# A change to a kernel

A Trainium2 kernel in Tile. Each change is traced through the code before it is run; then its result is given, and at the end why.

## The inputs

From the reference program:

~~~python
D_MODEL = 1024
BATCH = 1
SEQ = 512
DEPTH = 2
CHUNK = 64
N_MIXERS = 2
N_LAYERS_A = (DEPTH + N_MIXERS - 1) // N_MIXERS
N_LAYERS_B = DEPTH // N_MIXERS
CONV_A_WIDTH = 31
CONV_B_WIDTH = 3
N_GROUPS = 4
EXPERTS_PER_GROUP = 8
N_EXPERTS = N_GROUPS * EXPERTS_PER_GROUP
TOP_K = 2
D_EXPERT = D_MODEL // 2
ROUTE_BLOCK = 128
ALPHA = (2.0 * DEPTH) ** 0.25
BETA = (8.0 * DEPTH) ** -0.25
LN_EPS = 1e-5
kernel_name = "hybrid_conv_hmoe_deepnorm_adaln"
_drawn_inputs = setup_inputs
def setup_inputs(seed: int = 0) -> dict:
    key = jax.random.key(seed)
    ks = jax.random.split(key, 26)
    D, F = D_MODEL, D_EXPERT
    nrm = lambda k, shape, s: jax.random.normal(k, shape, jnp.float32) * s
    return {
        "x": nrm(ks[0], (BATCH, SEQ, D), 1.0),
        "c": nrm(ks[1], (BATCH, D), 1.0),
        "ada_w": nrm(ks[2], (DEPTH, D, 6 * D), 0.5 * D ** -0.5),
        "ada_b": nrm(ks[3], (DEPTH, 6 * D), 0.01),
        "a_w_in": nrm(ks[4], (N_LAYERS_A, D, 2 * D), D ** -0.5),
        "a_b_in": nrm(ks[5], (N_LAYERS_A, 2 * D), 0.01),
        "a_w_dw": nrm(ks[6], (N_LAYERS_A, CONV_A_WIDTH, D), CONV_A_WIDTH ** -0.5),
        "a_b_dw": nrm(ks[7], (N_LAYERS_A, D), 0.01),
        "a_ln_g": 1.0 + nrm(ks[8], (N_LAYERS_A, D), 0.01),
        "a_ln_b": nrm(ks[9], (N_LAYERS_A, D), 0.01),
        "a_w_out": nrm(ks[10], (N_LAYERS_A, D, D), BETA * D ** -0.5),
        "a_b_out": nrm(ks[11], (N_LAYERS_A, D), 0.01),
        "b_w_in": nrm(ks[12], (N_LAYERS_B, D, 3 * D), D ** -0.5),
        "b_w_dw": nrm(ks[13], (N_LAYERS_B, CONV_B_WIDTH, D), CONV_B_WIDTH ** -0.5),
        "b_w_out": nrm(ks[14], (N_LAYERS_B, D, D), BETA * D ** -0.5),
        "mix_ln_g": 1.0 + nrm(ks[15], (DEPTH, D), 0.01),
        "mix_ln_b": nrm(ks[16], (DEPTH, D), 0.01),
        "ffn_ln_g": 1.0 + nrm(ks[17], (DEPTH, D), 0.01),
        "ffn_ln_b": nrm(ks[18], (DEPTH, D), 0.01),
        "r_w_group": nrm(ks[19], (DEPTH, D, N_GROUPS), D ** -0.5),
        "r_b_group": nrm(ks[20], (DEPTH, N_GROUPS), 0.01),
        "r_w_expert": nrm(ks[21], (DEPTH, D, N_EXPERTS), D ** -0.5),
        "r_b_expert": nrm(ks[22], (DEPTH, N_EXPERTS), 0.01),
        "e_w_gate": nrm(ks[23], (DEPTH, N_EXPERTS, D, F), D ** -0.5),
        "e_w_up": nrm(ks[24], (DEPTH, N_EXPERTS, D, F), D ** -0.5),
        "e_w_down": nrm(ks[25], (DEPTH, N_EXPERTS, F, D), BETA * F ** -0.5),
    }
def setup_inputs(seed=0):
    import zlib
    import numpy as np
    out = dict(_drawn_inputs(seed))
    spreads = {}
    factors = {'a_b_in': 7.358,
     'a_b_dw': 4.652,
     'a_ln_g': 5.368,
     'a_ln_b': 7.573,
     'a_b_out': 3.825,
     'mix_ln_b': 2.744,
     'ffn_ln_g': 2.949,
     'ffn_ln_b': 8.099,
     'r_b_group': 4.645,
     'r_b_expert': 6.759}
    for name, (base, spread) in spreads.items():
        noise = np.random.default_rng([zlib.crc32(name.encode()), seed]).standard_normal(out[name].shape)
        drawn = base * np.exp(spread * noise) if base else spread * noise
        out[name] = __import__('jax').numpy.asarray(drawn.astype(out[name].dtype))
    for name, factor in factors.items():
        out[name] = (out[name] * factor).astype(out[name].dtype)
    return out
~~~

## The kernel

This version passes the check below.

~~~python
from collections import deque
from contextlib import ExitStack
import concourse.bass as bass
import concourse.tile as tile
from concourse import mybir
from concourse._compat import with_exitstack
F32 = mybir.dt.float32
F32R = mybir.dt.float32r
BF = mybir.dt.bfloat16
I32 = mybir.dt.int32
AF = mybir.ActivationFunctionType
OP = mybir.AluOpType
AX = mybir.AxisListType
ET = mybir.EngineType
D = 1024
SEQ = 512
KD = 8
NQ = 4
DEPTH = 2
NE = 32
NG = 4
CAP = 64
TAPS = 31
ALPHA = (2.0 * DEPTH) ** 0.25
EPS = 1e-5
RING = 6
NW2 = 21
LAST = 3
BIG = 1e30
FAR = 4096.0
PASSES = ((2, 2), (1, 1, 1, 1), (4,), (2, 2), (4,), (2, 2), (3, 1), (2, 2), (2, 2), (4,), (2, 2), (4,), (2, 2),
          (3, 1), (2, 2), (1, 1, 1, 1))
NP = len(PASSES)
SLOTS = [n for p in PASSES for n in p]
FIRST = [sum(len(p) for p in PASSES[:g]) for g in range(NP)]
RANKS = [-2, -1] + [0] * (NE - 2)
for _r, _p in enumerate(sorted(range(2, NE), key=lambda p: (-SLOTS[p], p))):
    RANKS[_p] = _r
TAPS_PE = (0, 0, 0, 0, 0, 0, 2, 11)
TAPS_G = (11, 11, 11, 11, 9, 9, 9, 7)
@with_exitstack
def trunk_kernel(ctx: ExitStack, tc: tile.TileContext, x, c, ada_w, ada_b, a_w_in, a_b_in, a_w_dw, a_b_dw,
                 a_ln_g, a_ln_b, a_w_out, a_b_out, b_w_in, b_w_dw, b_w_out, mix_ln_g, mix_ln_b, ffn_ln_g,
                 ffn_ln_b, r_w_group, r_b_group, r_w_expert, r_b_expert, e_w_gate, e_w_up, e_w_down, out,
                 dbg=None, stop=None):
    nc = tc.nc
    sb = ctx.enter_context(tc.tile_pool(name="sb", bufs=1))
    pp = ctx.enter_context(tc.tile_pool(name="pp", bufs=1, space=bass.MemoryType.PSUM))
    ctx.enter_context(tc.manual_schedule())
    V, S, G, PE = nc.vector, nc.scalar, nc.gpsimd, nc.tensor
    def T(shape, dt, tag, bufs=1):
        return sb.tile(shape, dt, name=tag, tag=tag, bufs=bufs)
    def W(shape, dt=F32):
        return sb.tile(shape, dt, name="w2", tag="w2", bufs=NW2)
    def M(shape, dt=F32):
        return sb.tile(shape, dt, name="w4", tag="w4", bufs=4)
    PB = {"a": 4, "b": 2, "c": 2}
    def P(tag, shape=(128, 512)):
        return pp.tile(list(shape), F32, name="p" + tag, tag=tag, bufs=PB[tag])
    def bc(ap, shape):
        return ap.to_broadcast(shape)
    todo, have = deque(), deque()
    state = {"out": 0}
    ids = {}
    def pump(n=RING):
        while todo and state["out"] < n:
            have.append(todo.popleft()())
            state["out"] += 1
    def unit():
        return have.popleft()
    def done(n=1):
        state["out"] -= n
        pump()
    def R(shape):
        return sb.tile(shape, F32, name="ring", tag="ring", bufs=RING)
    def u_ada(i, r, kp):
        def f():
            t = R([128, 2, 2048])
            w = ada_w[i, kp * 256:(kp + 1) * 256, r * 2048:(r + 1) * 2048].rearrange("(k p) n -> p k n", p=128)
            for z in (slice(0, 1), slice(1, 2)) if (i, r, kp) == (0, 0, 3) else (slice(0, 2),):
                nc.sync.dma_start(t[:, z], w[:, z])
            return t
        return f
    def u_ain(q):
        def f():
            t = R([128, KD, 2, 256])
            for h in (1, 0):
                nc.sync.dma_start(t[:, :, h, :], a_w_in[0, :, h * D + q * 256:h * D + q * 256 + 256]
                                  .rearrange("(k p) n -> p k n", p=128))
            return t
        return f
    def u_bin(nb):
        def f():
            t = R([128, 3, KD, 128])
            for z, part in enumerate((1, 2, 0)):
                nc.sync.dma_start(t[:, z], b_w_in[0, :, part * D + nb * 128:part * D + nb * 128 + 128]
                                  .rearrange("(k p) n -> p k n", p=128))
            return t
        return f
    def u_out(w, h):
        def f():
            t = R([128, 4, D])
            nc.sync.dma_start(t, w[h * 512:(h + 1) * 512, :].rearrange("(k p) n -> p k n", p=128))
            return t
        return f
    def experts(i, g):
        if g == 0:
            return [slice(0, 1), slice(1, 2)]
        if (i, g) not in ids:
            ids[i, g] = [bass.ds(nc.values_load(ids[i][:1, p:p + 1], engines=[ET.SP], min_val=0, max_val=NE - 1), 1)
                         for p in range(FIRST[g], FIRST[g] + len(PASSES[g]))]
        return ids[i, g]
    def u_gu(i, g, u):
        def f():
            n = 4 // len(PASSES[g])
            t = R([128, 4 // n, n, 2, 512])
            for s, e in enumerate(experts(i, g)):
                for z, w in enumerate((e_w_gate, e_w_up)):
                    nc.sync.dma_start(t[:, s, :, z, :], w[i, e, u * n * 128:(u + 1) * n * 128, :]
                                      .rearrange("o (k p) n -> p (o k) n", p=128))
            return t
        return f
    def u_dn(i, g, u):
        def f():
            n = 4 // len(PASSES[g])
            t = R([128, 4 // n, n, D])
            for s, e in enumerate(experts(i, g)):
                nc.sync.dma_start(t[:, s], e_w_down[i, e, u * n * 128:(u + 1) * n * 128, :]
                                  .rearrange("o (k p) n -> p (o k) n", p=128))
            return t
        return f
    def q_ada(i, r):
        return [u_ada(i, r, kp) for kp in range(4)]
    todo += q_ada(0, 0) + [u_ain(0)] + q_ada(0, 1) + [u_ain(1)] + q_ada(0, 2) + [u_ain(2), u_ain(3)]
    for i in range(DEPTH):
        if i == 1:
            todo += q_ada(1, 2) + [u_bin(nb) for nb in range(KD)]
        else:
            todo.append(u_ada(1, 0, 0))
        todo += [u_out((a_w_out, b_w_out)[i][0], h) for h in range(2)]
        if i == 0:
            todo += q_ada(1, 0)[1:] + q_ada(1, 1)
        for g in range(NP):
            n = len(PASSES[g])
            todo += [u_gu(i, g, u) for u in range(2 * n)] + [u_dn(i, g, u) for u in range(n)]
    rows = [W([128, 128]) for _ in range(5)]
    RC = {}
    def prow(E, t, r, ap):
        n = ap.shape[0]
        E.dma_start(rows[t][r:r + n, :], ap)
        return r + n
    r = prow(nc.sync, 0, 0, c.rearrange("o (r p) -> (o r) p", p=128))
    prow(nc.sync, 0, r, ada_b.rearrange("l (r p) -> (l r) p", p=128))
    X = T([128, NQ, D], F32, "X")
    nc.sync.dma_start(X, x[0].rearrange("(q p) d -> p q d", p=128))
    pump(1)
    r = 0
    for name, ap in (("b_in", a_b_in), ("b_dw", a_b_dw), ("ln_g", a_ln_g), ("ln_b", a_ln_b), ("b_out", a_b_out),
                     ("mg", mix_ln_g), ("mb", mix_ln_b), ("fg", ffn_ln_g), ("fb", ffn_ln_b)):
        RC[name] = r
        r = prow(nc.sync, 1, r, ap.rearrange("l (r p) -> (l r) p", p=128))
        if name == "b_out":
            pump(2)
    n1 = r
    prow(nc.sync, 2, 0, a_w_dw[0, :16].rearrange("k (r p) -> (k r) p", p=128))
    prow(nc.sync, 3, 0, a_w_dw[0, 16:].rearrange("k (r p) -> (k r) p", p=128))
    prow(nc.sync, 4, 0, b_w_dw[0].rearrange("k (r p) -> (k r) p", p=128))
    pump()
    def half(q, h):
        return X[:, q, h * 512:(h + 1) * 512]
    def load_router(i):
        t = W([128, KD, NG + NE])
        S.dma_start(t[:, :, :NG], r_w_group[i].rearrange("(k p) n -> p k n", p=128))
        S.dma_start(t[:, :, NG:], r_w_expert[i].rearrange("(k p) n -> p k n", p=128))
        return t
    IOTA = dict(allow_small_or_imprecise_dtypes=True)
    jp = W([128, 128], I32)
    G.iota(jp, pattern=[[1, 128]], base=0, channel_multiplier=-1)
    ident = T([128, 128], F32, "ident")
    V.tensor_scalar(ident, jp, 0.0, None, op0=OP.is_equal)
    before = T([128, 128], BF, "before")
    V.tensor_scalar(before, jp, 0.0, None, op0=OP.is_gt)
    ones_b = T([128, 128], BF, "ones_b")
    V.memset(ones_b, 1.0)
    mw = W([128, 128])
    V.memset(mw, 1.0 / D)
    epst = T([128, 1], F32, "epst")
    V.memset(epst, EPS)
    U = T([128, KD * SEQ], F32, "RC")
    ut = [U[:, (nb % 4) * 544:(nb % 4) * 544 + TAPS - 1 + SEQ] for nb in range(KD)]
    for nb in range(4):
        G.memset(ut[nb][:, :TAPS - 1], 0.0)
    slot = T([128, 128], F32, "slot")
    G.iota(slot, pattern=[[1, 128]], base=0, channel_multiplier=0, **IOTA)
    rev = T([128, NE], F32, "rev")
    G.iota(rev, pattern=[[-1, NE]], base=NE, channel_multiplier=0, **IOTA)
    lim = T([1, 8], F32, "lim")
    G.iota(lim, pattern=[[CAP, 8]], base=0, channel_multiplier=0, **IOTA)
    ecol = T([NE, 4], F32, "ecol")
    G.iota(ecol[:, 0:1], pattern=[[0, 1]], base=0, channel_multiplier=1, **IOTA)
    V.tensor_scalar(ecol[:, 1:2], ecol[:, 0:1], -1.0, float(NE), op0=OP.mult, op1=OP.add)
    V.tensor_scalar(ecol[:, 2:3], ecol[:, 0:1], 2.0, None, op0=OP.is_ge)
    V.tensor_scalar(ecol[:, 3:4], ecol[:, 0:1], 2.0, 0.0, op0=OP.subtract, op1=OP.min)
    rank = T([NE, NE], BF, "rank")
    cap = T([1, NE], BF, "cap")
    for p in range(NE):
        G.memset(rank[:, p:p + 1], float(RANKS[p]))
        G.memset(cap[:, p:p + 1], 32.0 * SLOTS[p])
    side = {}
    for kind in set(PASSES):
        if len(kind) > 1:
            t = side[kind] = T([128, len(kind)], F32, "side%d" % (len(side),))
            V.memset(t, 0.0)
            o = 0
            for s, n in enumerate(kind):
                for _ in range(n):
                    V.memset(t[o:o + 32, s:s + 1], 1.0)
                    o += 32
    rb = T([128, DEPTH, NG + NE], F32, "rb")
    for i in range(DEPTH):
        G.dma_start(rb[:, i, :NG], bc(r_b_group[i:i + 1, :], [128, NG]))
        G.dma_start(rb[:, i, NG:], bc(r_b_expert[i:i + 1, :], [128, NE]))
    colA = T([128, 104], F32, "colA")
    colP = T([128, n1], F32, "colP")
    dwc = W([128, TAPS * 8])
    dwb = T([128, 24], F32, "dwb")
    def columns(t, n, dst):
        p = P("b")
        PE.transpose(p[:, :n], rows[t][:n, :], ident[:n, :n])
        V.tensor_copy(dst, p[:, :n])
    def pcol(name, j, n=1):
        return colP[:, RC[name] + j:RC[name] + j + n]
    columns(0, 104, colA)
    cact = T([128, KD], F32, "cact")
    S.activation(cact, colA[:, :KD], AF.Silu)
    cw = W([128, KD, 32])
    V.tensor_copy(cw, bc(cact[:, :, None], [128, KD, 32]))
    mods = [T([128, 48], F32, f"mods{i}") for i in range(DEPTH)]
    class Ada:
        def __init__(self, i, r, tag):
            self.i, self.r, self.tag, self.k, self.p = i, r, tag, 0, None
        def step(self, n=1):
            for _ in range(n):
                if self.p is None:
                    self.p = P(self.tag)
                w = unit()
                for kk in range(2):
                    for j in range(4):
                        PE.matmul(self.p[32 * j:32 * j + 32, :], cw[:, self.k, :], w[:, kk, j * 512:(j + 1) * 512],
                                  start=self.k == 0, stop=self.k == KD - 1)
                    self.k += 1
                done()
            return self
        def copy(self):
            self.s = W([128, 512])
            S.activation(self.s, self.p, AF.Copy)
            return self
        def finish(self):
            i, r, s = self.i, self.r, self.s
            q = P(self.tag)
            for b in range(4):
                PE.transpose(q[:, b * 128:(b + 1) * 128], s[:, b * 128:(b + 1) * 128], ident)
            o = r * 16
            V.tensor_add(mods[i][:, o:o + 16].rearrange("p (j b) -> p b j", b=4),
                         q.rearrange("p (b j r) -> p b j r", b=4, r=32)[:, :, :, 0],
                         colA[:, 8 + i * 48 + o:8 + i * 48 + o + 16].rearrange("p (j b) -> p b j", b=4))
            for v in (1, 2, 4, 5):
                if v // 2 == r:
                    V.tensor_scalar(mod(i, v), mod(i, v), 1.0, None, op0=OP.add)
    def mod(i, v):
        return mods[i][:, v * 8:v * 8 + 8]
    def affine(g, b, sc, sh):
        a = T([128, KD], F32, "affA", 2)
        o = T([128, KD], F32, "affB", 2)
        V.tensor_mul(a, g, sc)
        V.tensor_mul(o, b, sc)
        V.tensor_add(o, o, sh)
        return a, o
    def row(cols, scale=1.0, tag="b"):
        res = []
        for h in range(2):
            p = P(tag)
            for b in range(4):
                PE.transpose(p[:, b * 128:(b + 1) * 128], bc(cols[:, h * 4 + b:h * 4 + b + 1], [128, 128]), ident)
            res.append(W([128, 512]))
            S.activation(res[h], p, AF.Copy, scale=scale)
        return res
    def split(hi, lo, x, E=None):
        S.activation(hi, x, AF.Copy)
        (E or V).tensor_sub(lo, x, hi.bitcast(F32))
    def mm3(p, ah, al, bh, bl, start, stop):
        PE.matmul(p, ah, bh, start=start, stop=False)
        PE.matmul(p, ah, bl, start=False, stop=False)
        PE.matmul(p, al, bh, start=False, stop=stop)
    def stats(q):
        st = T([128, 2, 6], F32, "bst", 2)
        for h in range(2):
            V.bn_stats(st[:, h, :], half(q, h))
        mv = T([128, 4], F32, "mv", 2)
        V.bn_aggr(mv[:, 0:2], st)
        S.activation(mv[:, 2:3], mv[:, 1:2], AF.Sqrt, bias=epst, scale=1.0)
        V.reciprocal(mv[:, 2:3], mv[:, 2:3])
        V.tensor_scalar(mv[:, 3:4], mv[:, 0:1], mv[:, 2:3], -1.0, op0=OP.mult, op1=OP.mult)
        return mv
    def ln(q):
        mv = stats(q)
        for h in range(2):
            S.activation(half(q, h), half(q, h), AF.Identity, bias=mv[:, 3:4], scale=mv[:, 2:3])
    def to_channels(q, a, o):
        res = []
        for h in range(2):
            p = P("b", (128, 4, 128))
            t = W([128, 4, 128])
            for b in range(4):
                k = h * 4 + b
                PE.transpose(p[:, b, :], X[:, q, k * 128:(k + 1) * 128], ident)
            for b in range(4):
                k = h * 4 + b
                if b % 2:
                    S.activation(t[:, b, :], p[:, b, :], AF.Identity, bias=o[:, k:k + 1], scale=a[:, k:k + 1])
                else:
                    V.tensor_scalar(t[:, b, :], p[:, b, :], a[:, k:k + 1], o[:, k:k + 1], op0=OP.mult, op1=OP.add)
            res.append(t)
        return res
    def scale_rows(q, a, o):
        for h in range(2):
            G.tensor_mul(half(q, h), half(q, h), a[h])
            G.tensor_add(half(q, h), half(q, h), o[h])
    class Out:
        def __init__(self, grow):
            self.w, self.grow, self.ws, self.ready = [unit(), unit()], grow, {}, -1
        def fold(self, k):
            self.ws[k] = []
            for h in range(2):
                z = self.w[k // 4][:, k % 4, h * 512:(h + 1) * 512]
                G.tensor_mul(z, z, self.grow[h])
                hi = W([128, 512], F32R)
                S.activation(hi, z, AF.Copy)
                self.ws[k].append((hi, W([128, 512], F32R), z))
        def low(self, k):
            self.ready = k
            for hi, lo, z in self.ws[k]:
                V.tensor_sub(lo, z, hi.bitcast(F32))
            if k % 4 == 3:
                done()
        def run(self, uT, pre, uh, ul, rnd, flex, turn, logits):
            def u(k):
                pre(k)
                S.activation(uh[:, k, :], uT[k // 2][:, k % 2, :], AF.Copy)
            def u_low(k):
                V.tensor_sub(ul[:, k, :], uT[k // 2][:, k % 2, :], uh[:, k, :].bitcast(F32))
            def prod(k, q):
                qs = slice(q * 128, (q + 1) * 128)
                for h in range(2):
                    mm3(acc[q, h], uh[:, k, qs], ul[:, k, qs], *self.ws[k][h][:2], start=k == 0, stop=k == KD - 1)
            u(0)
            u_low(0)
            if rnd:
                self.low(0)
                self.fold(1)
            u(1)
            if rnd:
                rnd.copy().finish()
            acc = {(q, h): P("bcaa"[q]) for q in range(NQ) for h in range(2)}
            for k in range(KD):
                if k + 2 < KD:
                    self.fold(k + 2)
                    u(k + 2)
                if k + 1 < KD:
                    u_low(k + 1)
                    if k + 1 > self.ready:
                        self.low(k + 1)
                if k < KD - LAST:
                    for q in range(NQ):
                        prod(k, q)
            for q in range(NQ):
                if q == 3:
                    turn(0)
                for k in range(KD - LAST, KD):
                    prod(k, q)
                for h in range(2):
                    V.scalar_tensor_tensor(half(q, h), half(q, h), ALPHA, acc[q, h], op0=OP.mult, op1=OP.add)
                ln(q)
            for q in range(NQ):
                logits(q)
                if q < NQ - 1:
                    turn(q + 1)
                    if flex and q < 2:
                        flex.step()
    xT = [M([128, 2, SEQ]) for _ in range(4)]
    for k in range(KD):
        p = P("a")
        for q in range(NQ):
            PE.transpose(p[:, q * 128:(q + 1) * 128], X[:, q, k * 128:(k + 1) * 128], ident)
        if k % 2:
            S.activation(xT[k // 2][:, k % 2, :], p, AF.Copy)
        else:
            V.tensor_copy(xT[k // 2][:, k % 2, :], p)
    first = Ada(0, 0, "b").step(3)
    for t, n, dst in ((1, n1, colP), (2, 128, dwc[:, :128]), (3, 120, dwc[:, 128:]), (4, 24, dwb)):
        columns(t, n, dst)
    first.step().copy().finish()
    hT = T([128, KD, SEQ], F32, "RB")
    for k in range(KD):
        V.tensor_scalar(hT[:, k, :], xT[k // 2][:, k % 2, :], mod(0, 1)[:, k:k + 1], mod(0, 0)[:, k:k + 1],
                        op0=OP.mult, op1=OP.add)
    uT = [M([128, 2, SEQ]) for _ in range(4)]
    vt = [uT[k // 2][:, k % 2, :] for k in range(KD)]
    pm = P("c")
    def conv(nb):
        u = ut[nb]
        def src(j):
            return u[:, j:j + SEQ], dwc[:, j * 8 + nb:j * 8 + nb + 1]
        ne, ng = TAPS_PE[nb], TAPS_G[nb]
        vp = W([128, 512])
        for j in range(ng):
            a, wj = src(j)
            z = W([128, 512]) if j else vp
            S.activation(z, a, AF.Copy, scale=wj)
            if j:
                G.tensor_add(vp, vp, z)
        if ne:
            pe = P("a")
            for j in range(ne):
                PE.matmul(pe, diag[nb][j // 4][:, j % 4, :], src(ng + j)[0], start=j == 0, stop=j == ne - 1)
        acc = [P("b"), P("b")]
        for n, j in enumerate(range(ng + ne, TAPS)):
            a, wj = src(j)
            if n < 2:
                V.tensor_scalar(acc[n], a, wj, 0.0 if n else pcol("b_dw", nb), op0=OP.mult, op1=OP.add)
            else:
                V.scalar_tensor_tensor(acc[n % 2], a, wj, acc[n % 2], op0=OP.mult, op1=OP.add)
        if ne:
            V.tensor_add(vp, vp, acc[1])
            V.tensor_add(vt[nb], vp, acc[0])
            V.tensor_add(vt[nb], vt[nb], pe)
        else:
            V.tensor_add(vp, vp, acc[0])
            V.tensor_add(vt[nb], vp, acc[1])
    diag = {}
    def build_diag(nb):
        diag[nb] = [W([128, 4, 128]) for _ in range(0, TAPS_PE[nb], 4)]
        for j in range(TAPS_PE[nb]):
            t = TAPS_G[nb] + j
            S.activation(diag[nb][j // 4][:, j % 4, :], ident, AF.Copy, scale=dwc[:, t * 8 + nb:t * 8 + nb + 1])
    def conv_mean(nb):
        PE.matmul(pm, mw, vt[nb], start=nb == 0, stop=nb == KD - 1)
    rounds = {1: Ada(0, 1, "c"), 3: Ada(0, 2, "c")}
    w = None
    for nb in range(KD):
        if nb % 2 == 0:
            w = unit()
        s = slice((nb % 2) * 128, (nb % 2) * 128 + 128)
        pg, pa = P("a"), P("a")
        for p, h in ((pg, 1), (pa, 0)):
            for k in range(KD):
                PE.matmul(p, w[:, k, h, s], hT[:, k, :], start=k == 0, stop=k == KD - 1)
            if h and nb - 1 in rounds:
                rounds[nb - 1].finish()
        sg = W([128, 512])
        S.activation(sg, pg, AF.Sigmoid, bias=pcol("b_in", 8 + nb), scale=1.0)
        V.scalar_tensor_tensor(ut[nb][:, TAPS - 1:], pa, pcol("b_in", nb), sg, op0=OP.add, op1=OP.mult)
        if nb % 2 == 1:
            done()
        if nb >= 2:
            conv_mean(nb - 2)
        if nb == 5:
            build_diag(6)
            build_diag(7)
        conv(nb)
        if nb in rounds:
            rounds[nb].step(4).copy()
        if nb == 6:
            rnd = Ada(1, 0, "c").step()
        if nb == 3:
            grow = row(mod(0, 2), tag="a")
            gbc = T([128, KD], F32, "cact")
            V.scalar_tensor_tensor(gbc, pcol("b_out", 0, 8), 1.0 / ALPHA, mod(0, 2), op0=OP.mult, op1=OP.mult)
        if nb == 4:
            gb = row(gbc, tag="a")
        if nb >= 4:
            for h in range(2):
                G.tensor_add(half(nb - 4, h), half(nb - 4, h), gb[h])
    aff, off = affine(pcol("mg", 0, 8), pcol("mb", 0, 8), mod(0, 4), mod(0, 3))
    res = Out(grow)
    rw = load_router(0)
    res.fold(0)
    conv_mean(KD - 2)
    conv_mean(KD - 1)
    pv = P("a", (128, 128))
    pick = W([128, NQ, 128])
    G.memset(pick, 0.0)
    for q in range(NQ):
        G.memset(pick[32 * q:32 * q + 1, q, :], 1.0)
    for k in range(KD):
        V.tensor_sub(vt[k], vt[k], pm)
        sq = W([128, 512])
        S.activation(sq, vt[k], AF.Square)
        for q in range(NQ):
            PE.matmul(pv[32 * q:32 * q + 32, :], mw[:, 32 * q:32 * q + 32], sq[:, q * 128:(q + 1) * 128],
                      start=k == 0, stop=k == KD - 1)
    rs = W([128, 128])
    S.activation(rs, pv, AF.Sqrt, bias=epst, scale=1.0)
    V.reciprocal(rs, rs)
    pr = P("a")
    for q in range(NQ):
        PE.matmul(pr[:, q * 128:(q + 1) * 128], pick[:, q, :], rs, start=True, stop=True)
    rsb = W([128, 512])
    S.activation(rsb, pr, AF.Copy)
    rnd.step(3)
    def conv_norm(k):
        V.tensor_mul(vt[k], vt[k], rsb)
        S.activation(vt[k], vt[k], AF.Silu, bias=pcol("ln_b", k), scale=pcol("ln_g", k))
    pre = conv_norm
    for i in range(DEPTH):
        if i:
            aff, off = affine(pcol("mg", i * 8, 8), pcol("mb", i * 8, 8), mod(i, 4), mod(i, 3))
            rw = load_router(i)
        L = W([128, NQ, NG + NE])
        O = T([128, NQ, NE], BF, "r_O")
        r4 = T([128, 7, NQ], F32, "r_4")
        gm, m1, m2, gw, w1, rest, kk = [r4[:, n, :] for n in range(7)]
        nh, nl = T([128, KD, SEQ], F32R, "RB"), T([128, KD, SEQ], F32R, "RC")
        flex = Ada(1, 1, "a") if i == 0 else None
        def b4(ap, n):
            return bc(ap[:, :, None], [128, NQ, n])
        hr = {}
        def turn(q):
            hr[q] = to_channels(q, aff, off)
        def logits(q):
            p = P("c")
            for k in range(KD):
                PE.matmul(p[:, :NG + NE], hr[q][k // 4][:, k % 4, :], rw[:, k, :], start=k == 0, stop=k == KD - 1)
            V.tensor_add(L[:, q, :], p[:, :NG + NE], rb[:, i, :])
            qs = slice(q * 128, (q + 1) * 128)
            split(nh[:, :, qs], nl[:, :, qs], X[:, q, :].rearrange("p (k n) -> p k n", n=128), G)
        res.run(uT, pre, nh, nl, None if i else rnd, flex, turn, logits)
        o1, o2 = W([128, NQ, NE]), W([128, NQ, NE])
        def first_max(dst, m, src, n):
            V.tensor_reduce(m, src, axis=AX.X, op=OP.max)
            V.tensor_tensor(dst, src, b4(m, n), op=OP.is_equal)
            V.tensor_mul(dst, dst, bc(rev[:, None, NE - n:], [128, NQ, n]))
            V.tensor_reduce(kk, dst, axis=AX.X, op=OP.max)
            V.tensor_tensor(dst, dst, b4(kk, n), op=OP.is_equal)
        Lg, Le = L[:, :, :NG], L[:, :, NG:]
        Leg = Le.rearrange("p q (g e) -> p q g e", g=NG)
        go = T([128, NQ, NG], F32, "r_go")
        first_max(go, gm, Lg, NG)
        V.tensor_scalar(go, go, -1.0, BIG, op0=OP.add, op1=OP.mult)
        V.tensor_add(Leg, Leg, bc(go[:, :, :, None], [128, NQ, NG, NE // NG]))
        first_max(o1, m1, Le, NE)
        V.scalar_tensor_tensor(Le, o1, -BIG, Le, op0=OP.mult, op1=OP.add)
        first_max(o2, m2, Le, NE)
        V.tensor_add(O, o1, o2)
        arow = row(pcol("mg", i * 8, 8), ALPHA)
        brow = row(pcol("mb", i * 8, 8), ALPHA)
        GF = row(mod(i, 5))
        if flex:
            flex.step()
        cnt = P("b")
        for q in range(NQ):
            PE.matmul(cnt[:, :NE], ones_b, O[:, q, :], start=q == 0, stop=q == NQ - 1)
        cntc = P("b")
        for q in range(NQ):
            PE.matmul(cntc[:NE, :1], O[:, q, :], ones_b[:, :1], start=q == 0, stop=q == NQ - 1)
        pos = P("a", (128, NQ, 128))
        for q in range(NQ):
            for j in range(q):
                PE.matmul(pos[:, q, :NE], ones_b, O[:, j, :], start=j == 0, stop=False)
            PE.matmul(pos[:, q, :NE], before, O[:, q, :], start=q == 0, stop=True)
        if flex:
            flex.step().copy()
        rk = W([NE, 3, NE])
        kc = T([NE, 2], F32, "r_kc")
        V.memset(rk[:, 1, :], 1.0)
        V.scalar_tensor_tensor(rk[:, 0, :], cnt[:NE, :NE], 2.0 * NE, rev[:NE, :], op0=OP.mult, op1=OP.add)
        V.scalar_tensor_tensor(kc[:, 1:2], cntc[:NE, :1], 2.0 * NE, ecol[:, 1:2], op0=OP.mult, op1=OP.add)
        S.activation(kc[:, 0:1], cntc[:NE, :1], AF.Copy)
        VW = W([128, 2, NQ, NE])
        V.scalar_tensor_tensor(VW[:, 0], pos[:, :, :NE], FAR, O, op0=OP.add, op1=OP.mult)
        V.tensor_scalar(VW[:, 0], VW[:, 0], -FAR, None, op0=OP.add)
        V.scalar_tensor_tensor(rk[:, 2, 2:], rk[:, 0, 2:], kc[:, 1:2], rk[:, 1, 2:], op0=OP.is_gt, op1=OP.mult,
                               accum_out=kc[:, 1:2])
        V.tensor_scalar(kc[:, 1:2], kc[:, 1:2], ecol[:, 2:3], ecol[:, 3:4], op0=OP.mult, op1=OP.add)
        perm = rk[:, 0, :]
        V.tensor_scalar(perm, rank, kc[:, 1:2], None, op0=OP.is_equal)
        def by_place(z, tag):
            p = P("a")
            for q in range(NQ):
                PE.transpose(p[:NE, q * 128:(q + 1) * 128], VW[:, z, q, :], ident)
            t = W([NE, 512])
            S.activation(t, p[:NE, :], AF.Copy)
            p = P("a", (128, NQ, 128))
            for q in range(NQ):
                PE.matmul(p[:, q, :NE], t[:, q * 128:(q + 1) * 128], perm, start=True, stop=True)
            d = T([128, NQ, NE], F32, tag)
            V.tensor_copy(d, p[:, :, :NE])
            return d
        Vd = by_place(0, "Vd")
        pid = P("a")
        PE.matmul(pid[:1, :NE], ecol[:, 0:1], perm, start=True, stop=True)
        PE.matmul(pid[:1, NE:2 * NE], kc[:, 0:1], perm, start=True, stop=True)
        def hits(dst, e):
            V.tensor_tensor(dst, bc(slot[:, None, :dst.shape[2]], dst.shape), bc(e[:, :, None], dst.shape),
                            op=OP.is_equal)
        def onehot(Q):
            t = [W([128, 2, 256], F32R) for _ in range(2)]
            for h in range(2):
                o = 0
                for g in (2 * Q, 2 * Q + 1):
                    s = 0
                    while s < len(PASSES[g]):
                        n = PASSES[g].count(PASSES[g][s])
                        c = 32 * PASSES[g][s]
                        e = FIRST[g] + s
                        sh = [128, 2, n, c]
                        V.tensor_tensor(t[h][:, :, o:o + n * c].rearrange("p q (n c) -> p q n c", c=c),
                                        bc(slot[:, None, None, :c], sh), bc(Vd[:, 2 * h:2 * h + 2, e:e + n, None], sh),
                                        op=OP.is_equal)
                        s += n
                        o += n * c
            return t
        def gather(oh, dst, k0):
            p = P("c", (128, 2, 256))
            for k in (k0, k0 + 1):
                for q in range(NQ):
                    for z, src in enumerate((nh, nl)):
                        PE.matmul(p[:, k - k0], src[:, k, q * 128:(q + 1) * 128], oh[q // 2][:, q % 2, :],
                                  start=q == 0 and z == 0, stop=q == NQ - 1 and z == 1)
            k = k0
            S.activation(dst[k // 4][:, k % 4], p[:, 0], AF.Identity, bias=off[:, k:k + 1], scale=aff[:, k:k + 1])
            k = k0 + 1
            V.tensor_scalar(dst[k // 4][:, k % 4], p[:, 1], aff[:, k:k + 1], off[:, k:k + 1], op0=OP.mult, op1=OP.add)
        ohs = [onehot(0)]
        ids[i] = T([1, NE], I32, "ids")
        V.tensor_copy(ids[i], pid[:1, :NE])
        nbf = W([1, 2, NE, 8])
        V.tensor_tensor(nbf[:, 0], bc(lim[:, None, :], [1, NE, 8]), bc(cap[:, :, None], [1, NE, 8]), op=OP.add)
        V.tensor_tensor(nbf[:, 1], bc(pid[:1, NE:2 * NE, None], [1, NE, 8]), nbf[:, 0], op=OP.is_gt)
        xes = [[M([128, 4, 256]) for _ in range(2)]]
        for k in range(0, KD, 2):
            gather(ohs[0], xes[0], k)
        if flex:
            flex.finish()
        def weights_by_place():
            ge = T([128, NQ, NG], F32, "r_ge")
            V.tensor_sub(ge, Lg, b4(gm, NG))
            S.activation(ge, ge, AF.Exp)
            V.tensor_sub(m2, m2, m1)
            S.activation(m2, m2, AF.Exp)
            V.tensor_reduce(gw, ge, axis=AX.X, op=OP.add)
            V.reciprocal(gw, gw)
            V.tensor_scalar(w1, m2, 1.0, None, op0=OP.add)
            V.reciprocal(w1, w1)
            V.tensor_mul(w1, w1, gw)
            V.tensor_mul(m2, m2, w1)
            V.tensor_mul(o1, o1, b4(w1, NE))
            V.tensor_mul(o2, o2, b4(m2, NE))
            V.tensor_add(VW[:, 1], o1, o2)
            d = by_place(1, "Wd")
            nbs = W([1, NE + 1])
            V.tensor_reduce(nbs[:, :NE], nbf[:, 1], axis=AX.X, op=OP.add)
            V.tensor_reduce(nbs[:, NE:], nbs[:, :NE], axis=AX.X, op=OP.max)
            V.tensor_copy(nbi, nbs)
            ohs.append(onehot(1))
            return d
        nbi = T([1, NE + 1], I32, "nbi")
        for q in range(NQ):
            scale_rows(q, arow, brow)
        if dbg is not None and stop == f"mix{i}":
            nc.sync.dma_start(dbg.rearrange("(q p) d -> p q d", p=128), X)
            return
        def cmat(ohq, C=None):
            p = P("c")
            for q in range(NQ):
                PE.transpose(p[:, q * 128:(q + 1) * 128], ohq(q), ident)
            if C is None:
                C = W([128, 512], F32R)
            S.activation(C, p, AF.Copy)
            return C
        def slot_weights(ohq, e, kind):
            n = len(kind)
            p = P("c")
            for q in range(NQ):
                PE.matmul(p[:, :n], ohq(q), Wd[:, q, e:e + n], start=q == 0, stop=q == NQ - 1)
            w = T([128, 5], F32, "ws", 4)
            if n == 1:
                V.tensor_copy(w[:, 4:5], p[:, :1])
            else:
                V.scalar_tensor_tensor(w[:, :n], p[:, :n], 1.0, side[kind], op0=OP.mult, op1=OP.mult,
                                       accum_out=w[:, 4:5])
            return w[:, 4:5]
        def finish_rows(q):
            for h in range(2):
                V.tensor_mul(half(q, h), half(q, h), arow[h])
                G.tensor_add(half(q, h), half(q, h), brow[h])
            nc.sync.dma_start(out[0, q * 128:(q + 1) * 128, :], X[:, q, :])
        def add_out(q, d, p):
            V.tensor_add(half(q, d), half(q, d), p)
        def combine(pend, j):
            if pend is not None:
                C, ys = pend
                q, d = divmod(j, 2)
                p = P("b")
                for z in range(2):
                    PE.matmul(p, C[:, q * 128:(q + 1) * 128], ys[d][z], start=z == 0, stop=z == 1)
                add_out(q, d, p)
        def block(e, rest, eid, tiles):
            (C, yh, yl, oh), (xa, xb), ox, wt = tiles
            t = oh.rearrange("p (q c) -> p q c", q=NQ)
            for s in range(2):
                hits(t[:, :, s * CAP:(s + 1) * CAP], rest)
            w = slot_weights(lambda q: t[:, q, :].bitcast(F32), e, (4,))
            cmat(lambda q: t[:, q, :].bitcast(F32), C)
            for h, xt in enumerate((xa, xb)):
                p = P("c")
                for q in range(NQ):
                    for z, src in enumerate((nh, nl)):
                        PE.matmul(p.rearrange("p (k n) -> p k n", n=128), t[:, q, :],
                                  src[:, 4 * h:4 * h + 4, q * 128:(q + 1) * 128], start=q == 0 and z == 0,
                                  stop=q == NQ - 1 and z == 1)
                S.activation(xt, p, AF.Copy)
                p = P("c", (128, 4, 128))
                for b in range(4):
                    PE.transpose(p[:, b, :], xt[:, b * 128:(b + 1) * 128], ident)
                for b in range(4):
                    k = h * 4 + b
                    S.activation(ox[h][:, b], p[:, b, :], AF.Identity, bias=off[:, k:k + 1], scale=aff[:, k:k + 1])
            p = P("c")
            for k in range(KD):
                for z, src in enumerate((e_w_gate, e_w_up)):
                    S.dma_start(wt[:, z, :], src[i, eid, k * 128:(k + 1) * 128, :].rearrange("o p n -> p (o n)"))
                for f in range(2):
                    PE.matmul(p[f * 64:f * 64 + 64, :], ox[k // 4][:, k % 4, :CAP], wt[:, :, f * 256:(f + 1) * 256],
                              start=k == 0, stop=k == KD - 1)
            S.activation(xa[:, :256], p[:, :256], AF.Silu)
            V.tensor_mul(xa[:, :256], xa[:, :256], p[:, 256:])
            p = P("c")
            for b in range(2):
                PE.transpose(p[:, b * 128:(b + 1) * 128], xa[:, b * 128:(b + 1) * 128], ident)
            V.tensor_copy(xb[:, :256], p[:, :256])
            p = P("c")
            for f in range(4):
                o = f % 2 * 128 + f // 2 * 64
                S.dma_start(wt.rearrange("p a b -> p (a b)"),
                            e_w_down[i, eid, f * 128:(f + 1) * 128, :].rearrange("o p n -> p (o n)"))
                for d in range(2):
                    PE.matmul(p[d * 64:d * 64 + 64, :], xb[:, o:o + 64], wt[:, d, :], start=f == 0, stop=f == 3)
            for d in range(2):
                z = slice(d * 64, d * 64 + 64)
                V.scalar_tensor_tensor(xa[z], p[z], w[z], GF[d][z], op0=OP.mult, op1=OP.mult)
            split(yh, yl, xa)
            for q in range(NQ):
                for d in range(2):
                    p = P("b")
                    z = slice(d * 64, d * 64 + 64)
                    for j in range(2):
                        PE.matmul(p, C[z, q * 128:(q + 1) * 128], (yh, yl)[j][z], start=j == 0, stop=j == 1)
                    add_out(q, d, p)
        def blocks(j):
            return nc.values_load(nbi[:1, j:j + 1], min_val=0, max_val=SEQ // CAP)
        def beyond():
            most = blocks(NE)
            with tc.If(most > 0):
                tiles = ([W([128, 512], F32R) for _ in range(4)], [W([128, 512]) for _ in range(2)],
                         [W([128, 4, 128]) for _ in range(2)], M([128, 2, 512]))
                for e in range(NE):
                    n = blocks(e)
                    with tc.If(n > 0):
                        eid = bass.ds(nc.values_load(ids[i][:1, e:e + 1], engines=[ET.Activation], min_val=0,
                                                     max_val=NE - 1), 1)
                        V.tensor_scalar(rest, Vd[:, :, e], float(CAP - 32 * SLOTS[e]), None, op0=OP.add)
                        with tc.For_i(0, n):
                            V.tensor_scalar(rest, rest, -float(CAP), None, op0=OP.add)
                            block(e, rest, eid, tiles)
        pend = None
        for g, kind in enumerate(PASSES):
            Q, j = divmod(g, 2)
            ns = len(kind)
            per = 4 // ns
            cols, o = [], 0
            for n in kind:
                cols.append((32 * o, 32 * (o + n)))
                o += n
            ohq = lambda q: ohs[Q][q // 2][:, q % 2, j * 128:(j + 1) * 128].bitcast(F32)
            if g == NP - 1:
                beyond()
            pgu = [P("a"), P("a")]
            for k in range(KD):
                if k % per == 0:
                    w = unit()
                for z in range(2):
                    for s, (a, b) in enumerate(cols):
                        PE.matmul(pgu[z][a:b, :], xes[Q][k // 4][:, k % 4, j * 128 + a:j * 128 + b],
                                  w[:, s, k % per, z, :], start=k == 0, stop=k == KD - 1)
                if k % per == per - 1:
                    done()
                if k:
                    combine(pend, k - 1)
                if g == 0 and k == 2:
                    Wd = weights_by_place()
                if g == NP - 1 and k == 6:
                    arow, brow = row(pcol("fg", i * 8, 8)), row(pcol("fb", i * 8, 8))
                if k == 5:
                    ws = slot_weights(ohq, FIRST[g], kind)
                    C = cmat(ohq)
            hid = W([128, 512])
            S.activation(hid, pgu[0], AF.Silu)
            V.tensor_mul(hid, hid, pgu[1])
            combine(pend, 7)
            if Q + 1 < NP // 2:
                if j == 0:
                    xes.append([M([128, 4, 256]) for _ in range(2)])
                gather(ohs[Q + 1], xes[Q + 1], 4 * j)
            pt = P("c")
            for b in range(4):
                PE.transpose(pt[:, b * 128:(b + 1) * 128], hid[:, b * 128:(b + 1) * 128], ident)
            hT = W([128, 512])
            V.tensor_copy(hT, pt)
            if Q + 1 < NP // 2:
                gather(ohs[Q + 1], xes[Q + 1], 4 * j + 2)
            pd = [P("a"), P("a")]
            for f in range(4):
                if f % per == 0:
                    w = unit()
                for d in range(2):
                    for s, (a, b) in enumerate(cols):
                        PE.matmul(pd[d][a:b, :], hT[:, f * 128 + a:f * 128 + b],
                                  w[:, s, f % per, d * 512:(d + 1) * 512], start=f == 0, stop=f == 3)
                if f % per == per - 1:
                    done()
            ys = []
            for d in range(2):
                y = W([128, 512])
                V.scalar_tensor_tensor(y, pd[d], ws, GF[d], op0=OP.mult, op1=OP.mult)
                yh, yl = W([128, 512], F32R), W([128, 512], F32R)
                split(yh, yl, y)
                ys.append((yh, yl))
            pend = (C, ys)
            if j == 1 and Q + 2 < NP // 2:
                ohs.append(onehot(Q + 2))
        if dbg is not None and stop == f"moe{i}":
            for j in range(8):
                combine(pend, j)
            nc.sync.dma_start(dbg.rearrange("(q p) d -> p q d", p=128), X)
            return
        if i == DEPTH - 1:
            for q in range(NQ):
                for d in range(2):
                    combine(pend, 2 * q + d)
                ln(q)
                if q:
                    finish_rows(q - 1)
            finish_rows(NQ - 1)
            break
        aff, off = affine(pcol("fg", i * 8, 8), pcol("fb", i * 8, 8), mod(1, 1), mod(1, 0))
        hh = T([128, KD, SEQ], F32R, "RB")
        hl = T([128, KD, SEQ], F32R, "RC")
        uT = [M([128, 2, SEQ]) for _ in range(4)]
        rnd = Ada(1, 2, "c")
        def channels(q):
            qs = slice(q * 128, (q + 1) * 128)
            for h, t in enumerate(to_channels(q, aff, off)):
                split(hh[:, 4 * h:4 * h + 4, qs], hl[:, 4 * h:4 * h + 4, qs], t, G if h else V)
        for q in range(NQ):
            for d in range(2):
                combine(pend, 2 * q + d)
            ln(q)
            if q:
                channels(q - 1)
                rnd.step()
        channels(NQ - 1)
        for q in range(NQ):
            scale_rows(q, arow, brow)
        def weights(nb):
            w = unit()
            res = []
            for z in range(3):
                for h in range(2):
                    s = W([128, 4, 128], F32R), W([128, 4, 128], F32R)
                    split(*s, w[:, z, 4 * h:4 * h + 4, :])
                    res.append(s)
            done()
            return res
        rnd.step().copy()
        nxt = weights(0)
        for nb in range(KD):
            ws = nxt
            pw = [P("a") for _ in range(3)]
            for qs in (slice(0, 256), slice(256, 512)) if nb == 0 else (slice(0, 512),):
                for z in range(3):
                    for k in range(KD):
                        wh, wl = ws[2 * z + k // 4]
                        mm3(pw[z][:, qs], wh[:, k % 4, :], wl[:, k % 4, :], hh[:, k, qs], hl[:, k, qs], start=k == 0,
                            stop=k == KD - 1)
            if nb + 1 < KD:
                nxt = weights(nb + 1)
            if nb == 0:
                rnd.finish()
            if nb == 3:
                grow = row(mod(1, 2), tag="c")
            sg = W([128, 512])
            S.activation(sg, pw[0], AF.Copy)
            u = W([128, SEQ])
            V.tensor_mul(u, sg, pw[1])
            t = W([128, 512])
            V.tensor_scalar(t, u, dwb[:, 16 + nb:17 + nb], None, op0=OP.mult)
            for j in (1, 2):
                V.scalar_tensor_tensor(t[:, j:], u[:, :SEQ - j], dwb[:, (2 - j) * 8 + nb:(2 - j) * 8 + nb + 1], t[:, j:],
                                       op0=OP.mult, op1=OP.add)
            V.tensor_mul(uT[nb // 2][:, nb % 2, :], t, pw[2])
        res = Out(grow)
        for k in range(2):
            res.fold(k)
            res.low(k)
        pre = lambda k: None
_INS = ['x', 'c', 'ada_w', 'ada_b', 'a_w_in', 'a_b_in', 'a_w_dw', 'a_b_dw', 'a_ln_g', 'a_ln_b', 'a_w_out', 'a_b_out',
        'b_w_in', 'b_w_dw', 'b_w_out', 'mix_ln_g', 'mix_ln_b', 'ffn_ln_g', 'ffn_ln_b', 'r_w_group', 'r_b_group',
        'r_w_expert', 'r_b_expert', 'e_w_gate', 'e_w_up', 'e_w_down']
_OUTS = [((1, 512, 1024), 'float32')]
def kernel(**inputs):
    import numpy as _np
    import concourse.bacc as _bacc
    import concourse.tile as _tile
    from concourse import mybir as _mybir
    from concourse.bass_utils import run_bass_kernel_spmd as _run
    nc = _bacc.Bacc("TRN2", target_bir_lowering=False, num_devices=1)
    arrays, args = {}, []
    for name in _INS:
        a = _np.ascontiguousarray(inputs[name])
        arrays[f"in_{name}_dram"] = a
        args.append(nc.dram_tensor(f"in_{name}_dram", a.shape, _mybir.dt.from_np(a.dtype), kind="ExternalInput").ap())
    for i, (shape, dtype) in enumerate(_OUTS):
        dt = _mybir.dt.from_np(_np.dtype(dtype))
        args.append(nc.dram_tensor(f"out_{i}_dram", shape, dt, kind="ExternalOutput").ap())
    with _tile.TileContext(nc) as tc:
        trunk_kernel(tc, *args)
    r = _run(nc, [arrays], core_ids=[0])
    got = tuple(r.results[0][f"out_{i}_dram"] for i in range(len(_OUTS)))
    return got[0]
~~~

## The check

Each version is built for the chip and then run in the instruction-level simulator with its race detector on. The run must end, and the outputs must be finite and agree with the reference within bounds. A version can fail by a data race, a semaphore race, a deadlock, NaN or inf, wrong values, a read of memory that it has not written, or a refusal by the build. The simulator fills memory that was never written with NaN and refuses most reads of bytes that still belong to an earlier tile. Tile gives a tile its slot at its first write; tiles of one tag take their slots in the order in which the code first writes them, while other ready work may be reordered; a deadlock over slots is found when the kernel is built.

## Change 1, to the kernel above

~~~diff
--- before.py
+++ after.py
@@ -36,8 +36,8 @@
 RANKS = [-2, -1] + [0] * (NE - 2)
 for _r, _p in enumerate(sorted(range(2, NE), key=lambda p: (-SLOTS[p], p))):
     RANKS[_p] = _r
-TAPS_PE = (0, 0, 0, 0, 0, 0, 2, 11)
-TAPS_G = (11, 11, 11, 11, 9, 9, 9, 7)
+TAPS_PE = (0, 0, 0, 0, 0, 0, 0, 11)
+TAPS_G = (11, 11, 11, 11, 11, 11, 11, 8)
 @with_exitstack
 def trunk_kernel(ctx: ExitStack, tc: tile.TileContext, x, c, ada_w, ada_b, a_w_in, a_b_in, a_w_dw, a_b_dw,
                  a_ln_g, a_ln_b, a_w_out, a_b_out, b_w_in, b_w_dw, b_w_out, mix_ln_g, mix_ln_b, ffn_ln_g,
@@ -343,7 +343,7 @@
                 V.tensor_sub(lo, z, hi.bitcast(F32))
             if k % 4 == 3:
                 done()
-        def run(self, uT, pre, uh, ul, rnd, flex, turn, logits):
+        def run(self, uT, pre, uh, ul, extra, turn, logits):
             def u(k):
                 pre(k)
                 S.activation(uh[:, k, :], uT[k // 2][:, k % 2, :], AF.Copy)
@@ -355,12 +355,11 @@
                     mm3(acc[q, h], uh[:, k, qs], ul[:, k, qs], *self.ws[k][h][:2], start=k == 0, stop=k == KD - 1)
             u(0)
             u_low(0)
-            if rnd:
+            if extra:
                 self.low(0)
                 self.fold(1)
+                extra()
             u(1)
-            if rnd:
-                rnd.copy().finish()
             acc = {(q, h): P("bcaa"[q]) for q in range(NQ) for h in range(2)}
             for k in range(KD):
                 if k + 2 < KD:
@@ -382,11 +381,9 @@
                     V.scalar_tensor_tensor(half(q, h), half(q, h), ALPHA, acc[q, h], op0=OP.mult, op1=OP.add)
                 ln(q)
             for q in range(NQ):
-                logits(q)
                 if q < NQ - 1:
                     turn(q + 1)
-                    if flex and q < 2:
-                        flex.step()
+                logits(q)
     xT = [M([128, 2, SEQ]) for _ in range(4)]
     for k in range(KD):
         p = P("a")
@@ -478,9 +475,6 @@
             V.scalar_tensor_tensor(gbc, pcol("b_out", 0, 8), 1.0 / ALPHA, mod(0, 2), op0=OP.mult, op1=OP.mult)
         if nb == 4:
             gb = row(gbc, tag="a")
-        if nb >= 4:
-            for h in range(2):
-                G.tensor_add(half(nb - 4, h), half(nb - 4, h), gb[h])
     aff, off = affine(pcol("mg", 0, 8), pcol("mb", 0, 8), mod(0, 4), mod(0, 3))
     res = Out(grow)
     rw = load_router(0)
@@ -492,6 +486,8 @@
     G.memset(pick, 0.0)
     for q in range(NQ):
         G.memset(pick[32 * q:32 * q + 1, q, :], 1.0)
+    warm = T([128, 1], F32, "warm")
+    S.activation(warm, epst, AF.Sqrt)
     for k in range(KD):
         V.tensor_sub(vt[k], vt[k], pm)
         sq = W([128, 512])
@@ -501,13 +497,19 @@
                       start=k == 0, stop=k == KD - 1)
     rs = W([128, 128])
     S.activation(rs, pv, AF.Sqrt, bias=epst, scale=1.0)
+    S.activation(warm, epst, AF.Silu)
     V.reciprocal(rs, rs)
+    rnd.step()
     pr = P("a")
     for q in range(NQ):
         PE.matmul(pr[:, q * 128:(q + 1) * 128], pick[:, q, :], rs, start=True, stop=True)
     rsb = W([128, 512])
     S.activation(rsb, pr, AF.Copy)
-    rnd.step(3)
+    rnd.step(2)
+    def add_bias():
+        for q in range(NQ):
+            for h in range(2):
+                G.tensor_add(half(q, h), half(q, h), gb[h])
     def conv_norm(k):
         V.tensor_mul(vt[k], vt[k], rsb)
         S.activation(vt[k], vt[k], AF.Silu, bias=pcol("ln_b", k), scale=pcol("ln_g", k))
@@ -534,7 +536,7 @@
             V.tensor_add(L[:, q, :], p[:, :NG + NE], rb[:, i, :])
             qs = slice(q * 128, (q + 1) * 128)
             split(nh[:, :, qs], nl[:, :, qs], X[:, q, :].rearrange("p (k n) -> p k n", n=128), G)
-        res.run(uT, pre, nh, nl, None if i else rnd, flex, turn, logits)
+        res.run(uT, pre, nh, nl, None if i else add_bias, turn, logits)
         o1, o2 = W([128, NQ, NE]), W([128, NQ, NE])
         def first_max(dst, m, src, n):
             V.tensor_reduce(m, src, axis=AX.X, op=OP.max)
@@ -552,11 +554,8 @@
         V.scalar_tensor_tensor(Le, o1, -BIG, Le, op0=OP.mult, op1=OP.add)
         first_max(o2, m2, Le, NE)
         V.tensor_add(O, o1, o2)
-        arow = row(pcol("mg", i * 8, 8), ALPHA)
-        brow = row(pcol("mb", i * 8, 8), ALPHA)
-        GF = row(mod(i, 5))
         if flex:
-            flex.step()
+            flex.step(2)
         cnt = P("b")
         for q in range(NQ):
             PE.matmul(cnt[:, :NE], ones_b, O[:, q, :], start=q == 0, stop=q == NQ - 1)
@@ -569,7 +568,9 @@
                 PE.matmul(pos[:, q, :NE], ones_b, O[:, j, :], start=j == 0, stop=False)
             PE.matmul(pos[:, q, :NE], before, O[:, q, :], start=q == 0, stop=True)
         if flex:
-            flex.step().copy()
+            flex.step(2)
+            rnd.copy()
+            flex.copy()
         rk = W([NE, 3, NE])
         kc = T([NE, 2], F32, "r_kc")
         V.memset(rk[:, 1, :], 1.0)
@@ -641,6 +642,7 @@
         for k in range(0, KD, 2):
             gather(ohs[0], xes[0], k)
         if flex:
+            rnd.finish()
             flex.finish()
         def weights_by_place():
             ge = T([128, NQ, NG], F32, "r_ge")
@@ -665,11 +667,6 @@
             ohs.append(onehot(1))
             return d
         nbi = T([1, NE + 1], I32, "nbi")
-        for q in range(NQ):
-            scale_rows(q, arow, brow)
-        if dbg is not None and stop == f"mix{i}":
-            nc.sync.dma_start(dbg.rearrange("(q p) d -> p q d", p=128), X)
-            return
         def cmat(ohq, C=None):
             p = P("c")
             for q in range(NQ):
@@ -795,8 +792,17 @@
                                   w[:, s, k % per, z, :], start=k == 0, stop=k == KD - 1)
                 if k % per == per - 1:
                     done()
-                if k:
+                if g == 1:
+                    if k == 0:
+                        arow, brow = row(pcol("mg", i * 8, 8), ALPHA), row(pcol("mb", i * 8, 8), ALPHA)
+                        for q in range(NQ):
+                            scale_rows(q, arow, brow)
+                    for item in {3: (0,), 4: (1, 2), 5: (3, 4), 6: (5, 6)}.get(k, ()):
+                        combine(pend, item)
+                elif k:
                     combine(pend, k - 1)
+                if g == 0 and k == 6:
+                    GF = row(mod(i, 5))
                 if g == 0 and k == 2:
                     Wd = weights_by_place()
                 if g == NP - 1 and k == 6:
~~~

### Trace

1. The hunks in order.
- `TAPS_PE`/`TAPS_G`: channel block 6 loses its TensorE taps, blocks 4 to 6 get 11 ScalarE/GpSimd taps, and block 7 gets 8 plus 11.
- `run`: `rnd`/`flex` become `extra`. The line `rnd.copy().finish()` before `acc` is gone, and `logits(q)` now follows `turn(q + 1)`.
- Conv loop: the `gb` adds into `X` are removed there; `add_bias` makes them later on GpSimd.
- `warm`: a new [128, 1] SBUF tile written by two ScalarE activations.
- `rnd.step(3)` is split into 1 + 2 around `pr`.
- Routing: `arow`, `brow`, `GF` leave this place, and flex steps become 2 + 2. `rnd.copy()` sits beside `flex.copy()` after `pos`, and `rnd.finish()` beside `flex.finish()`.
- `scale_rows` and the `mix` debug dump are removed before the expert loop.
- Expert loop: `GF` at g = 0, k = 6; `arow`, `brow` and `scale_rows` at g = 1, k = 0; combines at g = 1 regrouped.

2. Tap counts. For nb = 6, `ne` = 0 and `ng` = 11, so DVE takes j = 11..30, and the `else` branch adds both accumulators. `build_diag(6)` makes an empty list that nothing reads. For nb = 7, ScalarE/GpSimd take j = 0..7, TensorE takes 8..18 and DVE takes 19..30: 8 + 11 + 12 = 31. The diagonals use `t = TAPS_G[nb] + j` = 8..18, in three tiles, agreeing with `src(ng + j)`. Every tap is used once.

3. Is the bias added before `X` is used? `add_bias` runs inside `run`, ahead of the first `scalar_tensor_tensor(half(q, h), ... ALPHA, acc ...)`. The earlier reader of `X`, the transposes into `xT`, comes before it in code. `gb` is two W tiles from nb = 4 and has no other reader. Both operands are SBUF, so GpSimd may take them. Closed by the `extra()` line, which precedes `acc`.

4. Space for `warm`. The large tags are w2 21 × 2048 = 43008, w4 4 × 4096 = 16384, ring 6 × 16384 = 98304, and X, RB, RC 3 × 16384 = 49152. Together they make 206845 or so; added exactly, 206848 bytes. The small constants and routing tiles (ident, before, ones_b, slot, rev, rb, colA, colP, mods, r_O, Vd, Wd, ids, nbi, ws and the rest) add to 5664 bytes, or about 5952 with each rounded up to 32 bytes. That is about 212800 of about 208 KiB (the Trainium skill's SBUF page gives 224 KiB less 16 KiB of scratch). The four bytes of `warm`, 32 when padded, still fit. Its reads are of `epst`, written by `V.memset(epst, EPS)`.

5. Ring order. The queue holds ada(1,0) unit 0, the two `u_out`, ada(1,0) units 1..3, ada(1,1) units 0..3, then experts. The consumers are `rnd` one step at nb = 6, `Out(grow)` two units, `rnd` 1 + 2 steps, flex 2 + 2. The match holds unit for unit.

6. PSUM tag "c" has two slots. Who holds them when `acc` is first written? `pm = P("c")` is first written by `conv_mean(0)` at nb = 2 and last read by `V.tensor_sub(vt[k], vt[k], pm)` at k = 7. `rounds[1]` and `rounds[3]` are copied at nb = 1 and 3, with `finish` tiles done at nb = 2 and 4. At nb = 6, `rnd = Ada(1, 0, "c").step()` first writes `rnd.p`, so it takes the other slot beside `pm`. The later steps write the same `self.p`. Its only reader is `copy`: `S.activation(self.s, self.p, AF.Copy)`.

7. Where is that reader now? Formerly it preceded `acc` inside `run`. Now it is `rnd.copy()` after the second `flex.step(2)`, which follows `res.run(...)`, `first_max`, `cnt`, `cntc` and `pos`. So `rnd.p` is live throughout `run`.

8. Run the first accumulation trip, k = 0. `acc = {(q, h): P("bcaa"[q]) ...}` gives q = 0 two "b" tiles, q = 1 two "c" tiles, and q = 2, 3 four "a" tiles. `prod(0, 0)` writes both "b" tiles. `prod(0, 1)`, h = 0, takes the "c" slot that `pm` left. For h = 1 the first matmul of `acc[1, 1]` needs a second "c" slot; one is `acc[1, 0]`, the other is `rnd.p`. `acc[1, 0]` is released only after its `scalar_tensor_tensor` read, which follows all its k products, queued on TensorE behind this one. So the matmul waits for `rnd.copy()`.

9. Could `rnd.copy()` be taken early, since its matmuls are complete? The kernel enters `manual_schedule()`, and ScalarE is strict FIFO per the Trainium skill's TensorE page. Ahead of the copy on ScalarE are the `ln(q)` activations for q = 1, which need `acc[1, 1]`. Even with reordering allowed, the destination `self.s = W([128, 512])` is a w2 tile, and w2 tiles are first written in code order. Ahead of it stand `L` and the `hr[q]` tiles of `turn`; `hr[1]` comes from `X` rows 1 after their residual add from `acc[1, 1]`. The copy waits on `acc[1, 1]` by that path too, so with TensorE's order fixed by `manual_schedule()` the cycle closes: `acc[1, 1]` → slot of `rnd.p` → `rnd.copy()` → work that needs `acc[1, 1]`.

10. Flex is tag "a", first written after `run`, when the four "a" accumulators are read by the residual adds. It holds one slot of four through `pos` and `by_place`, and is copied beside `rnd`. No cycle appears there.

11. The expert loop. At g = 1 the combines are item 0 at k = 3, items 1–2 at 4, 3–4 at 5, 5–6 at 6, and item 7 after the `hid` multiply; all eight appear once, each after `scale_rows` in code. `GF` exists at g = 0, k = 6, before the `y` products of g = 0. `arow` and `brow` are set at g = 1 before `scale_rows`. `rnd.finish()` fills `mods[1]` columns 0..15 before the `affine(..., mod(1, 1), mod(1, 0))` call at the end of layer 0. These lines raise no fault.

12. Weighing. Values, races and space show no fault on the lines traced. The one fault is certain and is met when slots are assigned: a "c" slot kept by `rnd.p` past the point where `acc` needs both. The forecast is a deadlock over PSUM slots, found by the build.

Verdict before the run: it deadlocks (chance of passing: 3 in 100).

### Result

The version deadlocked.

~~~text
DeadlockException: Deadlock detected!
Tile pc_1298 (needed by I-1326, InstMatmult from kernel.py::292) is waiting for a slot of tag 'c' of pool 'pp' (bufs=2); all of that tag's slots are held by pc_1054, pc_1297.
Tile w2_1423 (needed by I-1424, InstActivation from kernel.py::338) is waiting for a slot of tag 'w2' (without tag= or offset=, a tile's tag is its name) of pool 'sb' (bufs=21); all of that tag's slots are held by w2_1146, w2_1150, w2_1152, w2_1154, w2_1156, w2_1243, w2_1277, w2_1279, w2_1281, w2_1283, w2_1304, w2_1306, w2_1308, w2_1310, w2_1342, w2_1344, w2_1346, w2_1348, w2_1380, w2_1384, w2_224.
Tile ring_1515 (needed by I-1516, InstDMACopy from kernel.py::119) is waiting for a slot of tag 'ring' (without tag= or offset=, a tile's tag is its name) of pool 'sb' (bufs=6); all of that tag's slots are held by ring_1086, ring_1236, ring_1253, ring_1263, ring_1393, ring_752.
If the tiles on a line above must be live at the same time, raise bufs= for their tag or give some of them another tag.
  line 942, in kernel: with _tile.TileContext(nc) as tc:
~~~

## Trying a fix

Steps 8 and 9 found it: `pc_1054` is `rnd.p`, `pc_1297` is `acc[1, 0]`, and `pc_1298` is `acc[1, 1]`. All eight PSUM slots go to `acc`, so another tag cannot help. The sum must be copied to SBUF first; `finish` may stay late.

~~~diff
--- before.py
+++ after.py
@@ -506,5 +506,5 @@
     rsb = W([128, 512])
     S.activation(rsb, pr, AF.Copy)
-    rnd.step(2)
+    rnd.step(2).copy()
     def add_bias():
         for q in range(NQ):
@@ -570,5 +570,4 @@
         if flex:
             flex.step(2)
-            rnd.copy()
             flex.copy()
         rk = W([NE, 3, NE])
~~~

`rnd.p` now has its last read before `acc`, so tag "c" has both slots free. The new cost is one w2 tile held through `run`. Near the tail there are twelve weight tiles, two of `hr[0]`, `cw`, `rw` and this one: 17 of 21. The w2 and ring lines look like results of the stalled products. What remains is the later expert-loop moves, which the build has not yet reached. Chance of passing: 86 in 100.

The patched version passed the check.

The pass confirms that both "c" slots are free for `acc` and that 21 w2 slots suffice. It does not test the two edits singly, and the patched version was not run on a chip. The patch cures the fault by ending the tile's life before its slot is needed. It gives up only the late copy, keeping `finish` late. One w2 tile stays held past `run`, until `rnd.finish()`. By the code, a copy at the head of `add_bias` also stands before `acc`.

## Why change 1 failed

The rule comes from the code: `PB["c"]` = 2, and a slot is free for a new tile only after the last use of the old one, here its last read. A reader moved behind work that needs the slot closes a cycle when it cannot run ahead of that work, as under `manual_schedule()` here, and no other slot of the tag can come free. The kernel before the change was protected by `rnd.copy().finish()`, which stood before `acc`. The stalled products also keep the weight tiles of `fold` alive, so the w2 line follows from the same fault; the ring line very likely does too, since both went with it.

On a chip. The build stops while the instructions are being ordered, so no program exists and nothing reaches a chip.

The trace in hindsight. Steps 6 to 9 decided it and hold in their conclusion: `rnd.p` keeps a "c" slot past `acc`. Step 10 is false where it says that flex "holds one slot of four through `pos` and `by_place`". `flex.copy()` stands before `by_place`, so `flex.p` is released there, and `finish` takes a new "a" tile only after the gathers. Its conclusion of no cycle is unaffected. The sum 206848 in step 4 and the taps in step 2 hold. Step 9 names `L` and the `hr[q]` tiles as the w2 tiles in the way; the message shows w2 already stalled at an earlier activation, likely in `fold`, which strengthens the cycle. The patched version passes with the moved bias, rows, combines and the late `rnd.finish()` kept.

To carry over. When the last read of a tile is moved later, in PSUM or in SBUF, count the slots of its tag at every first write between the old and new places, and check whether the moved read stands behind work that needs those slots.
